# A change to a kernel

A Trainium2 kernel in Tile. Each change is traced through the code before it is run; then its result is given, and at the end why.

## The inputs

From the reference program:

~~~python
D_MODEL = 1024
BATCH = 1
SEQ = 1024
DEPTH = 1
CHUNK = 64
Q_BLOCK = 128
SB_HEADS = 8
SB_HEAD_DIM = 64
SB_WIDTH = SB_HEADS * SB_HEAD_DIM
HG_HEADS = 4
HG_HEAD_DIM = 128
HG_WIDTH = HG_HEADS * HG_HEAD_DIM
N_BRANCH = 2
D_FF = 4 * D_MODEL
IN_COLS = 3 * SB_WIDTH + 4 * HG_WIDTH + N_BRANCH * D_MODEL
EPS = 1e-6
kernel_name = "hybrid_stickbreak_hgrn2_gated_merge"
_drawn_inputs = setup_inputs
def setup_inputs(seed: int = 0) -> dict:
    key = jax.random.key(seed)
    ks = jax.random.split(key, 14)
    f32 = jnp.float32
    def nrm(k, shape, fan_in):
        return jax.random.normal(k, shape, f32) * (fan_in ** -0.5)
    return {
        "x": jax.random.normal(ks[0], (BATCH, SEQ, D_MODEL), f32),
        "norm1_g": 1.0 + 0.05 * jax.random.normal(ks[1], (DEPTH, D_MODEL), f32),
        "w_in": nrm(ks[2], (DEPTH, D_MODEL, IN_COLS), D_MODEL),
        "b_gate": 0.05 * jax.random.normal(ks[3], (DEPTH, N_BRANCH * D_MODEL), f32),
        "lb_logits": 0.5 * jax.random.normal(ks[4], (DEPTH + 1, HG_WIDTH), f32),
        "hg_norm_g": 1.0 + 0.05 * jax.random.normal(ks[5], (DEPTH, HG_WIDTH), f32),
        "w_o_sb": nrm(ks[6], (DEPTH, SB_WIDTH, D_MODEL), SB_WIDTH),
        "w_o_hg": nrm(ks[7], (DEPTH, HG_WIDTH, D_MODEL), HG_WIDTH),
        "w_out": nrm(ks[8], (DEPTH, D_MODEL, D_MODEL), D_MODEL),
        "norm2_g": 1.0 + 0.05 * jax.random.normal(ks[9], (DEPTH, D_MODEL), f32),
        "w_ff1": nrm(ks[10], (DEPTH, D_MODEL, D_FF), D_MODEL),
        "w_ff2": nrm(ks[11], (DEPTH, D_FF, D_MODEL), D_FF),
        "final_g": 1.0 + 0.05 * jax.random.normal(ks[12], (D_MODEL,), f32),
    }
def setup_inputs(seed=0):
    import zlib
    import numpy as np
    out = dict(_drawn_inputs(seed))
    spreads = {}
    factors = {'b_gate': 6.422, 'lb_logits': 2.921, 'hg_norm_g': 3.533}
    for name, (base, spread) in spreads.items():
        noise = np.random.default_rng([zlib.crc32(name.encode()), seed]).standard_normal(out[name].shape)
        drawn = base * np.exp(spread * noise) if base else spread * noise
        out[name] = __import__('jax').numpy.asarray(drawn.astype(out[name].dtype))
    for name, factor in factors.items():
        out[name] = (out[name] * factor).astype(out[name].dtype)
    return out
~~~

## The kernel

This version passes the check below. Parts that the changes do not touch are left out, as marked.

~~~python
# ... lines 1 to 5 stand in the diff
from concourse._compat import with_exitstack
from concourse.masks import make_identity, make_upper_triangular
F32 = mybir.dt.float32
F32R = mybir.dt.float32r
I32 = mybir.dt.int32
U8 = mybir.dt.uint8
AF = mybir.ActivationFunctionType
# ... lines 13 to 16 left out
P = 128
T = 1024
D = 1024
NT = T // P
KT = D // P
SBW = 512
HGW = 512
NHS = 8
DHS = 64
# ... lines 26 to 30 left out
C_F, C_I, C_QH, C_GH = 1536, 2048, 2560, 3072
C_GA, C_GB = 3584, 4608
# ... lines 33 to 50 left out
):
    nc = tc.nc
    X = x[0]
    OUT = out[0]
    W_IN, W_OSB, W_OHG, W_OUT = w_in[0], w_o_sb[0], w_o_hg[0], w_out[0]
# ... lines 56 to 60 left out
    spool = ctx.enter_context(tc.tile_pool(name="slots", bufs=N_FULL))
    hpool = ctx.enter_context(tc.tile_pool(name="halves", bufs=N_HALF))
    wpool = ctx.enter_context(tc.tile_pool(name="wts", bufs=2))
    psum = ctx.enter_context(tc.tile_pool(name="psum", bufs=8, space=PSUM))
    def slot(name, dt=F32):
        return spool.tile([P, 1024], dt, tag="s", name=name)
# ... lines 67 to 70 left out
    def bank(name):
        return psum.tile([P, 512], F32, tag="p", name=name)
    scratch = ctx.enter_context(
        tc.tile_pool(name="scratch", bufs=1, space=bass.MemoryType.DRAM)
    )
    def dram(name, shape):
        return scratch.tile(shape, F32, tag=name, name=name)
# ... lines 78 to 84 left out
    def after(ins, earlier):
        if earlier is not None and earlier.ins is not ins.ins:
            tc.add_manual_dep(ins.ins, earlier.ins.name, NOSYNC, reason="issue order")
        return ins
    def open_block(name):
        cur[0] = name
        lane = lanes[name]
        lane.gates = (lane.last,)
        if name == "main":
            lane.ends.append(lane.last)
        else:
            ends = lanes["main"].ends
            lane.gates += tuple(ends[-AHEAD : len(ends) - AHEAD + 1])
# ... lines 98 to 108 left out
    def load(dst, src):
        last_load[0] = after(nc.sync.dma_start(dst, src), last_load[0])
# ... lines 111 to 128 left out
    def hi_lo(h, l, src):
        hi_copy(h, src)
        return lo_sub(l, src, h)
    def mul(out, a, b):
        return nc.vector.tensor_tensor(out=out, in0=a, in1=b, op=ALU.mult)
# ... lines 134 to 141 left out
    def halves():
        return ((i, slice(i * 512, (i + 1) * 512)) for i in range(2))
# ... lines 144 to 147 left out
        for _ in range(n):
# ... lines 149 to 167 left out
    def load_vectors(i, j):
        prow[i] = slot_n(f"prow{i}", P)[:, 0:P]
        r0 = 0
        for src, n in vectors[i:j]:
            load(prow[i][r0 : r0 + n, :], src.rearrange("(a b) -> a b", b=P))
            r0 += n
    def turn_vectors(i, j):
        c0, n = (sum(n for _, n in v) for v in (vectors[:i], vectors[i:j]))
# ... lines 176 to 236 left out
    class Acts:
# ... lines 238 to 246 left out
        def mov(self, kt, half):
# ... lines 248 to 254 left out
    def norm_transpose(acts, half, b0, n, between=None):
# ... lines 256 to 264 left out
        ahead = 6 if between else 0
# ... lines 266 to 289 left out
    class Quads:
# ... lines 291 to 295 left out
        def fill(self, q, b0, src, name):
# ... lines 297 to 316 left out
        def split(self, i, kp, src, pr=0, n=4):
            if (i, kp) not in self.hl:
                self.hl[i, kp] = tuple(slot(f"sq{n_}{i}{kp}", F32R) for n_ in "hl")
            h, l = (self.part(t, pr, n) for t in self.hl[i, kp])
            self.last_lo = hi_lo(h, l, self.part(src, pr, n))
        def sums(self, pr, n, first=True, then=True):
# ... lines 323 to 354 left out
        def form(self, i, k, c0=0, n=512):
# ... lines 356 to 358 left out
    class Unit:
        late = False
        roomy = ()
# ... lines 362 to 369 left out
        def load(self, upto=None):
            self.raw = self.raw or []
            for i, dmas in list(enumerate(self.pieces))[len(self.raw) : upto]:
                if i in self.roomy:
                    r = slot(f"{self.name}r{i}")
                else:
                    r = wpool.tile([P, 1024], F32, tag="raw", name=f"{self.name}r{i}")
                for lo_c, n, src in dmas:
                    kt = src.shape[1]
                    dst = r.rearrange("p (k c) -> p k c", k=kt)
                    load(dst[:, :, lo_c : lo_c + n], src)
                self.raw.append(r)
        def split(self, upto=None):
# ... lines 383 to 389 left out
                    h = wpool.tile([P, 1024], F32R, tag="whi", name=f"{self.name}h{i}")
                    l = wpool.tile([P, 1024], F32R, tag="wlo", name=f"{self.name}l{i}")
# ... lines 392 to 403 left out
        for mat, c0, n in parts:
# ... lines 405 to 415 left out
        def add(self, units, body):
            self.jobs.append((units, body))
            return len(self.jobs)
# ... lines 419 to 456 left out
        def advance(self, n, upto):
            for _ in range(n):
                if self.pos >= upto or not self.step():
                    return
        def finish(self, upto):
            while self.pos < upto:
                if not self.step():
                    return
    st = Stream()
    def three(ps, wh, wl, xh, xl, first, last, goes_on=False):
        matmul(ps, wh, xh, start=first, stop=False, skip_group_check=goes_on)
        matmul(ps, wh, xl, start=False, stop=False, skip_group_check=goes_on)
        matmul(ps, wl, xh, start=False, stop=last, skip_group_check=goes_on)
    def proj_half(ps, hl, mov, nk, half, wcol=lambda k: k * P, ts=slice(0, 512)):
        wh, wl = hl
        for kt in range(nk):
            c = wcol(kt)
            xh, xl = (t[:, ts] for t in mov(kt, half))
            three(ps, wh[:, c : c + P], wl[:, c : c + P], xh, xl, kt == 0, kt == nk - 1)
            if kt % 2 == 1:
                yield
# ... lines 478 to 484 left out
        return st.add([u for _, u, _ in group], body)
    def token_steps(name, unit, acts, tbs, epilogue, n):
        pk = 1024 // n
        for tb in tbs:
            ps = bank(f"{name}_{tb}")[:, 0:n]
            for kt in range(KT):
                sh, sl = acts.stat(kt, tb)
                wh, wl = unit.hl[kt // pk]
# ... lines 493 to 525 left out
    def first_norms(tbs):
        (l, lc), (r, rc) = halves()
        means = half_means(tbs)
        for tb in tbs:
            first = tb == tbs[0]
# ... lines 531 to 552 left out
    vt, qk, osb = {}, {}, {}
# ... lines 554 to 567 left out
    def v_moves():
# ... lines 569 to 578 left out
        while v_stored:
# ... lines 580 to 583 left out
            end = vd[(tb + 1) * P : (tb + 1) * P + 1].rearrange("o (h d) -> d (o h)", d=DHS)
# ... lines 585 to 605 left out
    class FirstUnit(Unit):
        def load(self, upto=None):
            if self.raw is None:
                r = wpool.tile([P, 1024], F32, tag="raw", name=f"{self.name}r0")
                dst = r.rearrange("p (k c) -> p k c", k=KT)
                for ks in (slice(0, 4), slice(4, 8)):
                    for c, n, src in self.pieces[0]:
                        load(dst[:, ks, c : c + n], src[:, ks])
                self.raw = [r]
                self.hl = [
                    tuple(
                        wpool.tile([P, 1024], F32R, tag=n, name=f"{self.name}{n}")
                        for n in ("whi", "wlo")
                    )
                ]
        def split(self, part=None):
            if part is None:
                return
            cs = slice(part * 512, (part + 1) * 512)
            (h, l), r = self.hl[0], self.raw[0]
            hi_lo(h[:, cs], l[:, cs], r[:, cs])
    def first_job():
# ... lines 628 to 630 left out
        u_v.roomy = range(4)
        open_banks = {}
        def v_part(tb, kt, hi=True, lo=True):
# ... lines 634 to 636 left out
            sh, sl = xn.stat(kt, tb)
            wh, wl = (w[:, kt % 2 * 512 : (kt % 2 + 1) * 512] for w in u_v.hl[kt // 2])
# ... lines 639 to 653 left out
        def body():
# ... lines 655 to 678 left out
    turn_lo, scored = [None], [None]
# ... lines 680 to 685 left out
        for s0 in range(0, nk, step):
# ... lines 687 to 723 left out
    def turn(h, qb, between):
# ... lines 725 to 738 left out
        tiles = wTt[h, qc]
# ... lines 740 to 743 left out
        order = list(enumerate(tiles))
        for i, (th, tl) in order[::-1] if qb == NT - 1 else order:
# ... lines 746 to 752 left out
            for kb in range(n):
                s0 = (4 * i + kb) * P
# ... lines 755 to 762 left out
    to_come, od = {}, {}
    def values(h, qc):
        open_block("main")
        tiles = wTt.pop((h, qc))
# ... lines 767 to 780 left out
        for b in range(2):
            qb = 2 * qc + b
            kept = nc.scalar.activation(
                osb[h][:, qb * P : (qb + 1) * P], po[:, b * P : (b + 1) * P], AF.Identity,
                bias=v_end[:, qb, h : h + 1],
# ... lines 786 to 792 left out
    def keep_attended(queue=nc.scalar, behind=None):
# ... lines 794 to 800 left out
    hg_sum, hg_level = [None], [None]
# ... lines 802 to 805 left out
    def f_epilogue(h):
        def ep(ps, half):
# ... lines 808 to 810 left out
            nc.scalar.activation(as_half(pp, half), ps, AF.Sigmoid)
            nc.vector.tensor_scalar(
                out=k, in0=k, scalar1=oml[:, h : h + 1], scalar2=None, op0=ALU.mult
            )
            nc.vector.tensor_scalar(
# ... lines 816 to 819 left out
                op0=ALU.mult,
# ... lines 821 to 823 left out
    class ByParts(Unit):
        def split(self, upto=None):
            self.load()
            if self.hl is None:
                self.hl = []
            if upto is not None:
                Unit.split(self, upto)
    val_t, stored = {}, []
    u_i = wide_unit("wi", W_IN, C_I, HGW)
    u_i.__class__ = ByParts
    def turn_values(behind):
        while stored:
            t, vd = stored.pop()
# ... lines 837 to 839 left out
    def i_job():
        unit = u_i
        def ep(ps, tb):
            pair = tb // 2
            if tb % 2 == 0:
                val_t[pair] = slot(f"v{pair}")
            cs = slice(tb % 2 * 512, (tb % 2 + 1) * 512)
            turn_values(nc.scalar.copy(val_t[pair][:, cs], ps))
            if tb >= NT // 2 and tb % 2:
                vd = dram(f"vd{tb}", [P, 1024])
                nc.scalar.dma_start(vd, val_t[pair])
                stored.append((val_t[pair], vd))
        return st.add([unit], lambda: token_steps("pji", unit, xn, (*range(4, NT), *range(4)), ep, n=HGW))
    def silu_epilogue(h, key):
        def ep(ps, half):
# ... lines 855 to 861 stand in the diff
                return
            mul(t, ps, t)
        return ep
    j_f, j_q = {}, {}
    def f_job(h):
        u = cols_unit(f"wf{h}", [(W_IN, C_F + h * P, P)])
        j_f[h] = proj_jobs([(f"pjf{h}", u, f_epilogue(h))], xn)
    def q_job(h):
        u = cols_unit(f"wq{h}", [(W_IN, C_QH + h * P, P)])
        j_q[h] = proj_jobs([(f"pjq{h}", u, silu_epilogue(h, "q"))], xn)
# ... lines 872 to 874 left out
    def make_masks():
# ... lines 876 to 880 left out
        after(nc.vector.tensor_tensor(out=m_gt, in0=m_x, in1=m_s, op=ALU.is_gt), bounded[0])
        nc.vector.tensor_tensor(out=m_x, in0=m_x, in1=m_s, op=ALU.bitwise_xor)
        def add_mask(l, m_if, *ops):
# ... lines 884 to 886 left out
            for op in ops or (ALU.mult,):
# ... lines 888 to 891 left out
                masks.append(m)
        add_mask(0, m_gt)
        for l in range(1, 5):
            add_mask(l, m_gt, ALU.mult, ALU.is_gt)
# ... lines 896 to 899 left out
    def hg_levels(h):
        dec, k, q = (hg[h, n] for n in ("pp", "k", "q"))
        sc = hg[h, "sc"] = slot(f"sc{h}")
        def crossed(t, side, H, c=None, last=False):
            n = (512 if c is None else P) // (2 * H)
            step = 512 if H > 16 else 512 - H if side else 512 + H
# ... lines 906 to 957 left out
        def lay_half(l, S, half):
            H = 1 << l
            side = 1 if l > 4 else 1 - half
# ... lines 961 to 974 left out
        def diagonal(sums, behind=None):
# ... lines 976 to 978 left out
        for _, cs in halves():
# ... lines 980 to 985 left out
        for l in range(7):
            H = 1 << l
            n = T // (2 * H)
            if l < 2:
                sums = sums_of(pairs)
# ... lines 991 to 1024 left out
    def hg_tail(h):
# ... lines 1026 to 1034 left out
        for half in range(2):
# ... lines 1036 to 1044 left out
        for half in range(2):
# ... lines 1046 to 1050 left out
            for j in range(4 - half):
# ... lines 1052 to 1056 left out
                else:
                    hg_sum[0] = nc.vector.scalar_tensor_tensor(
# ... lines 1059 to 1062 left out
                        op0=ALU.mult,
                        op1=ALU.add,
                    )
        yield
        ons = []
        for half in range(2):
            open_block("main")
            po = bank(f"pho{h}_{half}")
            ssq = small.tile([P, 4], F32, tag="ssq4", name=f"hss{h}_{half}")
            on = slot_n(f"hon{h}_{half}", 512)
            for j in range(4):
                c = 4 * half + j
                cs, js = slice(c * P, (c + 1) * P), slice(j * P, (j + 1) * P)
# ... lines 1076 to 1078 left out
            for j in range(4):
                js = slice(j * P, (j + 1) * P)
                nc.scalar.activation(on[:, js], po[:, js], AF.Square, accum_out=ssq[:, j : j + 1])
            rstd = inv_rms(ssq, 4, 1.0 / P, f"hn{h}_{half}")
            mul(chunks(on), chunks(po), rstd.unsqueeze(2).to_broadcast([P, 4, P]))
            ons.append(on)
            yield
        for half, cs in halves():
            open_block("main")
            pot = bank(f"pot{h}_{half}")
            for j in range(4):
                js = slice(j * P, (j + 1) * P)
                transpose(pot[:, js], ons[half][:, js])
            nc.scalar.activation(
                as_half(on_t[:, cs], half), of_half(pot, half), AF.Copy,
                scale=prm[:, HGN + h : HGN + h + 1],
            )
            yield
        ohg[h] = on_t
    class Split:
        def __init__(self, name):
            self.name = name
            self.t = {}
        def put(self, i, src, behind=None):
            h, l = slot(f"{self.name}h{i}", F32R), slot(f"{self.name}l{i}", F32R)
            after(hi_lo(h, l, src), behind)
            self.t[i] = (h, l)
        def mov(self, kt, half):
# ... lines 1107 to 1113 stand in the diff
    def add(out, a, b):
        return nc.vector.tensor_tensor(out=out, in0=a, in1=b, op=ALU.add)
    def sub(out, a, b):
        return nc.vector.tensor_tensor(out=out, in0=a, in1=b, op=ALU.subtract)
    NG = KT + 2
    pd = [dram(f"pd{cb}", [P, 2, 512]) for cb in range(NG)]
    gd = [dram(f"gd{cb}", [P, 512]) for cb in range(NG)]
    yd = [dram(f"yd{cb}", [P, 2, 512]) for cb in range(KT)]
    tws = dram("tw", [512, 4, 512])
    tw = {i: tws[:, i - 1, :] for i in range(1, 5)}
    fd = {m: [dram(f"fd{m}{kp}", [P, 2, 512]) for kp in range(2)] for m in ("1", "2", "3", "4", "a")}
    def out_block(i, j):
        return W_OUT[i * 512 : (i + 1) * 512, j * 512 : (j + 1) * 512]
    def out_weight_sums():
        b11, b12, b21, b22 = (out_block(i, j) for i in range(2) for j in range(2))
        plain = ((1, b11), (3, b12), (2, b22), (4, b21))
        summed = ((1, b12), (3, b22), (2, tw[1]), (4, tw[2]))
        for op, ways in ((ALU.bypass, plain), (ALU.add, summed)):
            for i, src in ways:
                for r in range(4):
                    rs = slice(r * P, (r + 1) * P)
                    after(nc.gpsimd.dma_start(tw[i][rs], src[rs], accum_op=op), scored[0])
                    yield
    def gate_bias(which, cb):
        return prm[:, BG + which * KT + cb : BG + which * KT + cb + 1]
    def gate_cols(which, cb):
        if cb < KT:
            c0 = (C_GA, C_GB)[which] + cb * P
        else:
            c0 = C_GH + (2 * (cb - KT) + which) * P
        return slice(c0, c0 + P)
    class RawUnit(Unit):
        late = True
        turned = 0
        def __init__(self, cb):
# ... lines 1149 to 1153 left out
            if cb < KT:
                self.roomy = (1,)
        def split(self):
            if self.hl is not None:
                return
            self.load()
            ra, rb = self.raw
            h, l = (
                wpool.tile([P, 1024], F32R, tag=t, name=f"{self.name}{t}") for t in ("whi", "wlo")
            )
            hi_lo(h, l, ra)
            self.hl = [(h, l)]
        def split_t(self, behind=None, upto=3):
            ra, rb = self.raw
            while self.turned < upto:
                self.turned += 1
                if self.turned == 1:
                    after(sub(rb, ra, rb), behind)
                elif self.turned == 2:
                    after(sub(rb[:, 512:], rb[:, 512:], rb[:, 0:512]), behind)
                else:
                    t = slot(f"{self.name}t", F32R)
                    self.hl.append((t[:, 0:512], t[:, 512:]))
                    after(hi_lo(*self.hl[1], rb[:, 512:]), behind)
    raw_units = [RawUnit(cb) for cb in range(NG)]
    def raw_job(cb):
        u = raw_units[cb]
        def steps_of(ps, wt, w0, half_, k0, start):
            wh, wl = u.hl[wt]
            for k in range(4):
                c = (w0 + k) * P
                xh, xl = xn.mov(k0 + k, half_)
                three(
# ... lines 1187 to 1203 stand in the diff
            u.split_t()
# ... lines 1205 to 1211 stand in the diff
            yield from steps_of(ps, 0, 4, 0, 4, False)
            if cb < KT:
                nc.scalar.activation(g1, ps, AF.Sigmoid, bias=gate_bias(0, cb))
            else:
# ... lines 1216 to 1319 stand in the diff
        def load(self):
            cb = self.cb
            self.raw = [
                wpool.tile([P, 1024], F32, tag="raw", name=f"wg{cb}r{i}") for i in range(2)
            ]
            for i, s_, which in ((0, 0, 0), (0, 1, 1), (1, 1, 1)):
                load(
                    self.raw[i][:, s_ * 512 : (s_ + 1) * 512].rearrange("p (k c) -> p k c", k=4),
                    W_IN[i * 512 : (i + 1) * 512, gate_cols(which, cb)].rearrange(
                        "(k p) c -> p k c", p=P
                    ),
                )
            if cb >= KT:
                return
            self.wo = half(f"wor{cb}")
            load(
                self.wo.rearrange("p (k c) -> p k c", k=4),
                W_OHG[:, cb * P : (cb + 1) * P].rearrange("(k p) c -> p k c", p=P),
            )
        def load_sums(self):
# ... lines 1340 to 1342 left out
            if cb >= KT:
                load_g1(cb)
                return
            self.y = slot(f"yr{cb}")
            load(self.y.rearrange("p (k t) -> p k t", k=2), yd[cb])
        def split(self, behind=None):
            cb = self.cb
# ... lines 1350 to 1357 stand in the diff
                else wpool.tile([P, 1024], F32R, tag=t, name=f"{t}g{cb}")
                for t in ("whi", "wlo")
            )
            after(hi_lo(h, l, r1), behind)
            self.w = {6: (h[:, s0], l[:, s0]), 3: (h[:, s1], l[:, s1])}
            sub(r0[:, s1], r1[:, s1], r0[:, s1])
            h, l = (slot(f"tg{n}{cb}", F32R) for n in "hl")
            after(hi_lo(h, l, r0), behind)
            self.w.update({5: (h[:, s0], l[:, s0]), 7: (h[:, s1], l[:, s1])})
            if cb >= KT:
                return
            h, l = (half(f"wo{n}{cb}", F32R) for n in "hl")
            hi_lo(h, l, self.wo)
            self.hg = h, l
        def product(self, i, ps, start):
            open_block("fill")
            wh, wl = self.w[i]
            for k in range(4):
                c = k % 2 * 512
                xh, xl = (t[:, c : c + 512] for t in forms[i, k // 2])
                ws = slice(k * P, (k + 1) * P)
                three(ps, wh[:, ws], wl[:, ws], xh, xl, start and k == 0, k == 3, True)
        def hg_product(self, i):
            open_block("fill")
            ps = bank(f"pyh{self.cb}_{i}")
# ... lines 1383 to 1395 stand in the diff
                if which == 1:
                    muls(u2_sum)
                a_hg.put(h, ohg[h], u2_sum)
            def muls(behind=None):
                for (_, cs), t in zip(halves(), (first, second)):
                    after(mul(ohg[h][:, cs], ohg[h][:, cs], t), behind)
            if which == 0:
                muls()
            owed_gated.append(rest)
        def x6(self):
            self.X = bank(f"gX{self.cb}")
            self.product(6, self.X, True)
            self.u2 = half(f"gu{self.cb}")
            self.u2_sum = add(self.u2, self.p[:, 0:512], self.X)
            while owed_lo:
                after(owed_lo.pop()(), self.u2_sum)
            while owed_gated:
                owed_gated.pop(0)(self.u2_sum)
        def y5(self):
            self.Y = bank(f"gY{self.cb}")
            self.product(5, self.Y, True)
        def x7(self):
            self.product(7, self.X, False)
# ... lines 1419 to 1426 stand in the diff
                self.gated(0, g1r[self.cb], self.p[:, 512:1024])
                return
            ps = self.hg_product(1)
            p1, p14, y = self.p[:, 0:512], self.p[:, 512:1024], self.y[:, 512:1024]
            mul(y, y, p14)
            mul(p1, p1, ps)
            add(y, y, p1)
            self.out(1, y)
        def y3(self):
            self.product(3, self.Y, False)
            add(self.u2, self.u2, self.Y)
            self.gate(self.u2, 1)
        def early_half(self):
            if self.cb >= KT:
                self.gated(1, self.u2, self.p[:, 0:512])
# ... lines 1442 to 1444 left out
            mul(self.u2, self.u2, ps)
            add(y, y, self.u2)
            self.out(0, y)
        def out(self, i, y):
            kp, j = self.cb // 2, self.cb % 2
            if i == 0:
# ... lines 1451 to 1454 left out
                owed_lo.append(lambda: self.late_form(lo_sub(l, y, h), y))
            if self.cb < 4:
                return
            def put(m, t):
                nc.gpsimd.dma_start(fd[m][kp - 2][:, j, :], t)
            a, b = gp[self.cb - 4].y, self.y
            a11, a21, a12, a22 = (t[:, c : c + 512] for t in (a, b) for c in (0, 512))
            if i == 1:
                s1 = half(f"fs1{self.cb}")
                sub(s1, a21, a22)
                put("a", a22)
                sub(a21, a11, a21)
                sub(a11, s1, a11)
                if self.cb == KT - 1:
                    last_form.update({"3": a21, "2": a11})
                else:
                    put("3", a21)
                    put("2", a11)
                put("1", s1)
# ... lines 1474 to 1481 left out
    gates_in = gp[KT:] + [gp[4 * i + j] for j in range(4) for i in range(2)]
    SB_HELD = {KT: 4}
    def next_pair(n, m, behind):
        n.split(behind)
# ... lines 1486 to 1488 left out
    def gates():
        for v, n, m in zip(gates_in, gates_in[1:] + [None], gates_in[2:] + [None] * 2):
            v.x6()
            v.y5()
            if n and v.cb:
                next_pair(n, m, v.u2_sum if v.cb < KT else None)
            elif not n:
# ... lines 1496 to 1507 stand in the diff
    hres = []
    hn = Quads()
    hsrc, hd = {}, {}
    g2b = [None]
    def norm2_token(tb):
        hsrc[tb] = slot(f"hn{tb}")
        parts = 2 if tb == NT - 1 else 1
        cuts = [slice(i * D // parts, (i + 1) * D // parts) for i in range(parts)]
        sums = []
        for i, cs in enumerate(cuts):
# ... lines 1518 to 1524 left out
            sums.append(ssq)
        r = inv_rms(sums, 1, 1.0 / D, f"n2_{tb}")
        yield
        for cs in cuts:
            turn_dve(
                nc.vector.scalar_tensor_tensor(
                    out=hsrc[tb][:, cs], in0=hres[tb][:, cs], scalar=r, in1=g2b[0][:, cs],
                    op0=ALU.mult, op1=ALU.mult,
                )
            )
        hd[tb] = dram(f"hd{tb}", [P, D])
        after(nc.gpsimd.dma_start(hd[tb], hres[tb]), last_power[0])
    def out_unit(name, src):
        pieces = [src[i * 256 : (i + 1) * 256, :].rearrange("(k p) c -> p k c", p=P) for i in range(2)]
        return Unit(f"wout{name}", [[(0, 512, t)] for t in pieces], wide=True)
    out_form = {"11": out_unit("11", out_block(0, 0))}
    merged = {}
    def out_operands(w=(), m=(), behind=False):
        for n in w:
            out_form[n] = out_unit(n, tw[int(n)] if len(n) == 1 else out_block(int(n[0]) - 1, int(n[1]) - 1))
            out_form[n].split()
        for n in m:
# ... lines 1547 to 1561 left out
            def split(raw=raw):
                for h, l, r in raw:
                    hi_lo(h, l, r)
# ... lines 1565 to 1567 left out
    def out_product(ps, a, w, tb, start):
        open_block("fill")
        for k in range(4):
            c = k % 2 * 512
            sh, sl = (t[:, c + tb * P : c + (tb + 1) * P] for t in merged[a][k // 2])
            wh, wl = (t[:, c : c + 512] for t in out_form[w].hl[k // 2])
# ... lines 1574 to 1654 left out
    class UpPair:
        def __init__(self, j):
            self.j = j
        def load(self):
            self.raw = []
            for i in range(2):
                if self.j < 3:
                    r = slot(f"w1_{self.j}r{i}")
                else:
                    r = wpool.tile([P, 1024], F32, tag="raw", name=f"w1_{self.j}r{i}")
                r = r.rearrange("p (k c) -> p k c", k=4)
                src = W_F1[i * 512 : (i + 1) * 512, self.j * 256 : (self.j + 1) * 256]
                load(r, src.rearrange("(k p) c -> p k c", p=P))
                self.raw.append(r)
        def split(self):
            self.split_b11()
            self.split_b2()
        def split_b11(self):
            j = self.j
            r0 = self.raw[0]
# ... lines 1675 to 1683 left out
        def split_b2(self):
            j, r1 = self.j, self.raw[1]
            d_h, d_l = (
                (
                    slot(f"{t}u{j}", F32R)
                    if j == 2
                    else wpool.tile([P, 1024], F32R, tag=t, name=f"{t}u{j}")
# ... lines 1691 to 1697 left out
        def sums(self):
            r0, r1 = self.raw
            b11, b12, b21, b22 = (r[:, :, c : c + P] for r in (r0, r1) for c in (0, P))
            first = sub(b11, b12, b11)
# ... lines 1702 to 1719 left out
        def product(self, i, ps, start, stop=False, c0=0, n=512, ks=range(4)):
            open_block("fill")
            wh, wl = self.w[i]
            for k in ks:
                xh, xl = hn.form(i, k, c0, n)
                three(
                    ps[:, c0 : c0 + n], wh[:, k], wl[:, k], xh, xl, start and k == 0, k == 3, True
                )
        def put(self, m, t, n=1):
            dst = ad[self.j // 2][:, m - 1 : m - 1 + n, self.j % 2, :]
            nc.sync.dma_start(dst, t.rearrange("p (m t) -> p m t", m=n))
        def w1(self, c0=0, n=512):
# ... lines 1732 to 1737 left out
        def w2(self, c0=0, n=512, ks=range(4)):
# ... lines 1739 to 1841 left out
    def half_ssq(tb, n, behind=None):
# ... lines 1843 to 1852 left out
        else:
            ins = nc.gpsimd.tensor_scalar(
# ... lines 1855 to 1858 left out
        cs = slice(c0, c0 + 256)
# ... lines 1860 to 1870 left out
        for n, cs in (
            (n, slice(h.start + p * 512 // parts, h.start + (p + 1) * 512 // parts))
            for p in range(parts)
            for n, h in halves()
            if n in sides
        ):
# ... lines 1877 to 1899 left out
        s_, raw = {}, {}
        for m, b0, b1, _ in GROUPS[gi]:
# ... lines 1902 to 1905 left out
                    t = wpool.tile([P, 1024], F32, tag="raw", name=f"w2_{i}{q}")
# ... lines 1907 to 1918 left out
    def down_split(i):
# ... lines 1920 to 1922 left out
        s_, raw = din.pop(i)
        ops[i] = []
        for n_, (m, b0, b1, sign) in enumerate(GROUPS[gi]):
            tag = f"{m}_{c}"
            src = raw[b0]
            if b1 is not None:
                src = raw["12" if m == 3 else b1]
                ins = (add if sign > 0 else sub)(src, raw[b0], raw[b1])
# ... lines 1931 to 1941 left out
            sh, sl = (two_rows(slot(f"s{n}{tag}", F32R)) for n in "hl")
            after(hi_lo(sh, sl, s_[m]), behind)
            ops[i].append((m, sh, sl, th, tl))
    def down_products(c, tb, m, sh, sl, th, tl, c0=0, n=512, first=0, last=NCH - 1):
# ... lines 1946 to 1948 left out
        ts_, cs = slice(tb * P, (tb + 1) * P), slice(c0, c0 + n)
# ... lines 1950 to 1954 left out
    def land(m, tb, part=slice(0, 512)):
        for q, sign in LANDS[m]:
            h = hres[2 * tb + int(q[0]) - 1]
            c0 = (int(q[1]) - 1) * 512
            cs = slice(c0 + part.start, c0 + part.stop)
            ins = (add if sign > 0 else sub)(h[:, cs], h[:, cs], pmb[m, tb][:, part])
        return ins
    def mlp_down():
        for i, (gi, c) in enumerate(steps):
# ... lines 1964 to 1974 left out
            else:
                for tb in range(3):
# ... lines 1977 to 1979 left out
                    if tb == 2:
                        y = slot(f"y{NT - 3}")
                        roots[NT - 3] = None, y
                        product = times_gain(NT - 3, 512, None)
# ... lines 1984 to 2013 left out
            if last and c < 4:
# ... lines 2015 to 2018 left out
                mul(hres[2 * c + 1][:, 0:512], hres[2 * c + 1][:, 0:512], gfb[0][:, 0:512])
# ... lines 2020 to 2033 left out
    open_block("main")
    keep_warm(1)
    norm_transpose(xn, 0, 0, 2, lambda: keep_warm(1))
    st.advance(4, 1)
    u_v.split(2)
    norm1((2, 3), half_means((2, 3)))
    lo_now()
    st.advance(3, 1)
    norm_transpose(xn, 0, 2, 2)
    u_v.split()
    st.advance(5, 1)
    norm1(range(4, NT))
    st.advance(8, 1)
    norm_transpose(xn, 1, 0, 4)
    st.advance(4, 1)
    turns["on"] = False
    turn_vectors(1, 6)
    lower_bounds()
    make_masks()
    st.advance(8, j_qk[0])
    scores(*items[0])
# ... lines 2055 to 2064 stand in the diff
            weights(*items[i + 1])
        if i + 2 < len(items):
            st.finish(j_qk[items[min(i + 4, len(items) - 1)][0]])
# ... lines 2068 to 2074 stand in the diff
        done = want
        before = ready.popleft() if ready else None
        def between():
            if before:
                values(*before)
        r = turn(*it, between)
        if i == len(items) - 2:
            attended[0] = turn_lo[0]
        if it[1] != NT - 1:
            between()
# ... lines 2085 to 2100 stand in the diff
            for g in (lev, tail):
                if g is tail and h == 1 and turned and going and st.pos < j_i:
                    continue
                turned = turned or g is tail
                if next(g, StopIteration) is not StopIteration:
                    going = True
                    owed += FILL[h]
                    st.advance(int(owed), upto)
# ... lines 2109 to 2115 stand in the diff
    first = pairs[:2]
    turns["on"], turns["act"], turns["dve"] = True, None, None
    out_start()
    g2b[0] = slot("g2b")
    load(g2b[0], norm2_g[0].partition_broadcast(P))
    sides = {}
    def norm_from(tb):
        sides[tb] = norm2_token(tb)
        next(sides[tb])
    def norm_to(tb):
        for _ in sides[tb]:
            pass
    for tb in range(NT):
# ... lines 2129 to 2132 left out
        if tb in (4, 6):
            turns["on"] = tb == 4
            hn.fill(0, tb - 4, hsrc, "hn")
# ... lines 2136 to 2138 left out
    first[0].w1(0, 256)
    hn.fill(1, 0, hsrc, "hn")
    first[0].w1(256, 256)
    norm_to(NT - 1)
    first[1].w1()
    hn.sums(0, 2, then=False)
    hn.fill(1, 2, hsrc, "hn")
    pairs[2].split_b11()
    first[0].w2()
    first[1].w2()
    for u in first:
        last_evac[0] = after(u.sum_hi(1), last_evac[0])
    hn.sums(2, 2, then=False)
    first[0].sum_lo(1)
    hn.sum_form(6)
    after(first[1].sum_lo(1), hn.last_lo)
    pairs[2].w1()
    for u in first:
        u.x6()
    first[0].sum_split(0)
# ... lines 2159 to 2166 left out
    hn.sums(0, 4, first=False)
# ... lines 2168 to 2178 left out
def kernel(**inputs):
# ... lines 2180 to 2186 left out
    for name in _INS:
        a = _np.ascontiguousarray(inputs[name])
        arrays[f"in_{name}_dram"] = a
        args.append(
            nc.dram_tensor(
# ... lines 2192 to 2194 left out
    for i, (shape, dtype) in enumerate(_OUTS):
        dt = _mybir.dt.from_np(_np.dtype(dtype))
        args.append(nc.dram_tensor(f"out_{i}_dram", shape, dt, kind="ExternalOutput").ap())
# ... lines 2198 to 2202 left out
~~~

## The check

Each version is built for the chip and then run in the instruction-level simulator with its race detector on. The run must end, and the outputs must be finite and agree with the reference within bounds. A version can fail by a data race, a semaphore race, a deadlock, NaN or inf, wrong values, a read of memory that it has not written, or a refusal by the build. The simulator fills memory that was never written with NaN and refuses most reads of bytes that still belong to an earlier tile. Tile gives a tile its slot at its first write; tiles of one tag take their slots in the order in which the code first writes them, while other ready work may be reordered; a deadlock over slots is found when the kernel is built.

## Change 1, to the kernel above

~~~diff
--- before.py
+++ after.py
@@ -1,5 +1,6 @@
 from collections import deque
 from contextlib import ExitStack
+from itertools import chain
 import concourse.bass as bass
 import concourse.tile as tile
 from concourse import mybir
@@ -855,7 +856,7 @@
             t = hg_slot(h, key, half)
             ps, t = of_half(ps, half), as_half(t, half)
             nc.scalar.activation(t, ps, AF.Sigmoid)
-            if h < 2:
+            if h < 1:
                 x = as_half(slot_n(f"qx{h}_{half}", 512), half)
                 nc.scalar.copy(x, ps)
                 owed_wlo.append(lambda: mul(t, x, t))
@@ -1107,7 +1108,7 @@
             h, l = self.t[kt]
             s = slice(half * 512, (half + 1) * 512)
             return h[:, s], l[:, s]
-    a_sb, a_hg = Split("asb"), Split("ahg")
+    a_hg = Split("ahg")
     mgs = Acts("ms")
     def half(name, dt=F32):
         return hpool.tile([P, 512], dt, tag="h", name=name)
@@ -1187,17 +1188,18 @@
                     ps, wh[:, c : c + P], wl[:, c : c + P], xh, xl, start and k == 0, k == 3, True
                 )
                 if k % 2 == 1:
+                    if cb == KT - 1:
+                        next(side[0], None)
                     yield
         def body():
             p1, p14, g1 = (half(f"{n}_{cb}") for n in ("p1", "p14", "g1"))
             ps, p4 = bank(f"pga{cb}"), bank(f"pgq{cb}")
-            if 6 <= cb < KT:
-                load_g1(cb - 6)
-            if 5 <= cb < KT:
-                sb_units[cb - 5].load()
             if 3 <= cb < KT - 1:
                 osb[cb - 3] = slot(f"osr{cb}")
                 load(osb[cb - 3], od[cb - 3])
+            if cb == KT - 1:
+                sb_load(SB_ORDER[0])
+                side.extend((sb_forms(), sum_forms()))
             yield from steps_of(ps, 0, 0, 0, 0, True)
             hi_behind[0] = nc.scalar.copy(p1, ps)
             nc.scalar.dma_start(pd[cb][:, 0, :], p1)
@@ -1205,7 +1207,7 @@
             st.prefetch()
             hi_behind[0] = None
             yield from steps_of(p4, 1, 0, 1, 4, True)
-            add(p14, p1, p4)
+            sub(p14, p4, p1)
             if cb == 3 or cb == KT - 1:
                 whole_input(1, int(cb == KT - 1))
             nc.gpsimd.dma_start(pd[cb][:, 1, :], p14)
@@ -1216,104 +1218,200 @@
                 nc.scalar.activation(g1, ps, AF.Sigmoid)
                 mul(g1, ps, g1)
             nc.scalar.dma_start(gd[cb], g1)
-            if 4 <= cb < KT:
-                a_sb.put(cb - 4, osb.pop(cb - 4))
         return st.add([u], body)
     side, g1r = [], {}
     def load_g1(cb):
         g1r[cb] = half(f"g1r{cb}")
         load(g1r[cb], gd[cb])
     forms, whole = {}, {}
-    WAIT = 7
     def whole_input(i, j):
         for kp in range(2):
             h, l = (t.bitcast(F32) for t in xn.t[i, 2 * j + kp])
             nc.gpsimd.dma_start(l, h, accum_op=ALU.add)
             whole[i, j, kp] = l
     def sum_forms():
-        raw = whole
-        def split(m, kp, src):
-            forms[m, kp] = tuple(slot(f"gs{n}{m}{kp}", F32R) for n in "hl")
-            hi_lo(*forms[m, kp], src)
+        def split(m, i, j):
+            for kp in range(2):
+                forms[m, kp] = tuple(slot(f"gs{n}{m}{kp}", F32R) for n in "hl")
+                hi_lo(*forms[m, kp], whole[i, j, kp])
+                yield
+        def add_up(i, j, i2, j2):
+            for kp in range(2):
+                nc.gpsimd.dma_start(whole[i, j, kp], whole[i2, j2, kp], accum_op=ALU.add)
+                yield
+        yield from add_up(1, 1, 1, 0)
         for j in range(2):
             whole_input(0, j)
-        yield from range(WAIT)
-        s1, s2 = {}, {}
-        for kp in range(2):
-            s1[kp] = slot(f"gs1{kp}")
-            ins = add(s1[kp], raw[1, 0, kp], raw[1, 1, kp])
-            if kp == 0:
-                after(ins, hg_sum[0])
             yield
-        for kp in range(2):
-            split(5, kp, s1[kp])
-            yield
-        for kp in range(2):
-            s2[kp] = slot(f"gs2{kp}")
-            sub(s2[kp], s1[kp], raw[0, 0, kp])
-            yield
-            split(6, kp, s2[kp])
-            yield
+        yield
+        yield from add_up(1, 0, 0, 0)
+        yield from split(5, 1, 1)
+        yield from add_up(0, 0, 1, 1)
+        yield
+        yield from split(7, 1, 0)
         gates_in[0].load()
         gates_in[0].load_sums()
-        for kp in range(2):
-            s3 = slot(f"gs3{kp}")
-            sub(s3, raw[0, 0, kp], raw[1, 0, kp])
-            split(7, kp, s3)
+        yield
+        yield from add_up(0, 1, 0, 0)
+        yield from split(6, 0, 0)
+        gates_in[0].split()
+        gates_in[1].load()
+        yield
+        yield
+        yield from split(3, 0, 1)
+    SB_ORDER = (1, 6, 5, 7, 3, 4, 2)
+    sb_raw, sb_w, sb_s, sb_bank, sb_sum = {}, {}, {}, {}, {}
+    tv13 = dram("tv13", [512, 512])
+    tv = {1: tv13[0:256], 3: tv13[256:512]}
+    tv.update({i: dram(f"tv{i}", [256, 512]) for i in (2, 4)})
+    def sb_block(i, j):
+        return W_OSB[i * 256 : (i + 1) * 256, j * 512 : (j + 1) * 512]
+    def sb_weight_sums():
+        for t, op, src in (
+            (1, ALU.bypass, sb_block(0, 0)),
+            (3, ALU.bypass, sb_block(0, 1)),
+            (1, ALU.add, sb_block(0, 1)),
+            (3, ALU.add, sb_block(1, 1)),
+            (2, ALU.bypass, tv[1]),
+            (2, ALU.add, sb_block(1, 1)),
+            (4, ALU.bypass, tv[2]),
+            (4, ALU.add, sb_block(1, 0)),
+        ):
+            after(nc.gpsimd.dma_start(tv[t], src, accum_op=op), scored[0])
             yield
-        gates_in[0].split()
-        for kp in range(2):
-            s4 = slot(f"gs4{kp}")
-            sub(s4, raw[0, 1, kp], s2[kp])
-            split(3, kp, s4)
-            yield
-        gates_in[1].load()
-    sb_units = []
-    def sb_job(cp):
-        src = W_OSB[:, cp * 256 : (cp + 1) * 256].rearrange("(k p) c -> p k c", p=P)
-        unit = Unit(f"wo0{cp}", [[(0, 256, src)]])
-        unit.roomy = (0,)
-        sb_units.append(unit)
+    def sb_load(m):
+        plain = {1: (0, 0), 2: (1, 0), 3: (1, 1)}
+        sums = {5: 1, 7: 3, 6: 2, 4: 4}
+        src = sb_block(*plain[m]) if m in plain else tv[sums[m]]
+        sb_raw[m] = wpool.tile([P, 1024], F32, tag="raw", name=f"wo{m}r")
+        load(
+            sb_raw[m].rearrange("p (k c) -> p k c", k=2),
+            src.rearrange("(k p) c -> p k c", p=P),
+        )
+    def sb_split(m):
+        sb_w[m] = tuple(
+            wpool.tile([P, 1024], F32R, tag=t, name=f"wo{m}{t}") for t in ("whi", "wlo")
+        )
+        hi_lo(*sb_w[m], sb_raw.pop(m))
+    def sb_form(m):
+        h, l = sb_s[m] = tuple(slot(f"as{n}{m}", F32R) for n in "hl")
+        if m in (2, 4):
+            c0 = 0 if m == 2 else 512
+            r = slot(f"asr{m}")
+            for kk in range(2):
+                load(r[:, kk * 512 : (kk + 1) * 512], od[2 + kk][:, c0 : c0 + 512])
+            hi_lo(h, l, r)
+            return
+        first, c0 = {1: (0, 0), 6: (0, 0), 5: (2, 512), 7: (0, 512), 3: (2, 0)}[m]
+        for kk in range(2):
+            cs = slice(kk * 512, (kk + 1) * 512)
+            hi_lo(h[:, cs], l[:, cs], osb[first + kk][:, c0 : c0 + 512])
+    def sb_forms():
+        l, r = (cs for _, cs in halves())
+        pairs_ = ((osb[0], osb[2]), (osb[1], osb[3]))
+        sb_load(SB_ORDER[1])
+        sb_form(1)
+        yield
+        for a, b in pairs_:
+            sub(b[:, r], a[:, r], b[:, r])
+        yield
+        for a, _ in pairs_:
+            sub(a[:, r], a[:, l], a[:, r])
+        yield
+        for a, b in pairs_:
+            sub(a[:, l], b[:, r], a[:, l])
+        yield
+        for a, b in pairs_:
+            add(b[:, l], b[:, l], a[:, l])
+        yield
+        sb_split(1)
+        yield
+    def sb_job(order):
+        def product(m, cp):
+            open_block("fill")
+            (wh, wl), (sh, sl) = sb_w[m], sb_s[m]
+            name = {3: "Y", 5: "Y", 2: "W"}.get(m, "X")
+            start = m in (1, 5, 2)
+            if start:
+                sb_bank[name, cp] = bank(f"pys{name}{cp}")
+            ps = sb_bank[name, cp]
+            for k in range(2):
+                c = k * 512 + cp * P
+                ks = slice(k * 512, (k + 1) * 512)
+                three(
+                    ps, wh[:, c : c + P], wl[:, c : c + P], sh[:, ks], sl[:, ks],
+                    start and k == 0, k == 1, True,
+                )
+            return ps
+        def kept(ps, name):
+            t = half(name)
+            nc.scalar.copy(t, ps)
+            return t
+        def stored(cb, i, t, queue):
+            queue.dma_start(yd[cb][:, i, :], t)
+        def gated(cb, t):
+            g = g1r.pop(cb)
+            mul(t, t, g)
+            stored(cb, 0, t, nc.gpsimd)
+        def end(m, cp, ps):
+            if m == 1:
+                sb_sum[cp] = slot(f"pu{cp}")
+                nc.scalar.copy(sb_sum[cp][:, 0:512], ps)
+            p1, u2 = (sb_sum[cp][:, cs] for _, cs in halves())
+            if m == 6:
+                nc.scalar.copy(u2, ps)
+            elif m == 7:
+                t = kept(ps, f"yt{cp}")
+                sub(t, sb_bank["Y", cp], t)
+                stored(cp + 4, 1, t, nc.gpsimd)
+                load_g1(cp + 4)
+            elif m == 3:
+                sub(u2, ps, u2)
+                gated(cp + 4, u2)
+            elif m == 4:
+                stored(cp, 1, kept(ps, f"yz{cp}"), nc.scalar)
+                load_g1(cp)
+            elif m == 2:
+                add(p1, p1, ps)
+                gated(cp, p1)
         def body():
-            if cp == 0:
-                side.append(sum_forms())
-            for j in range(2):
-                cb = 2 * cp + j
-                if 1 < cb + 1 < KT:
-                    load_g1(cb + 1)
-                g1 = g1r[cb]
-                for i, cs in halves():
-                    ps = bank(f"pys{cb}_{i}")
-                    for _ in proj_half(
-                        ps, unit.hl[0], a_sb.mov, 4, i, lambda k: k * 256 + j * P
-                    ):
-                        next(side[0], None)
-                        yield
-                    if i == 0:
-                        mul(g1, ps, g1)
-                        nc.gpsimd.dma_start(yd[cb][:, i, :], g1)
-                    else:
-                        y = half(f"ys{cb}")
-                        nc.scalar.copy(y, ps)
-                        nc.scalar.dma_start(yd[cb][:, i, :], y)
-        return st.add([unit], body)
+            if order[0] == SB_ORDER[0]:
+                for _ in side[0]:
+                    pass
+                side.pop(0)
+            for m in order:
+                n = SB_ORDER.index(m)
+                ahead = SB_ORDER[n + 1 : n + 3]
+                for cp in range(4):
+                    end(m, cp, product(m, cp))
+                    if cp == 0 and ahead:
+                        sb_split(ahead[0])
+                        if len(ahead) > 1:
+                            sb_load(ahead[1])
+                    if cp == 1 and ahead:
+                        sb_form(ahead[0])
+                    next(side[0], None)
+                    yield
+        made = Unit("sb", [])
+        made.late, made.hl = True, []
+        return st.add([made], body)
     for h in range(1, NHS):
         j_qk[h] = proj_jobs([qk_item(h)], xn)
-        if h == 2:
+        if h == 3:
             raw_job(KT)
-        if h == 4:
-            q_job(0)
+    q_job(0)
     f_job(0)
     f_job(1)
+    j_att = j_f[1]
     q_job(1)
+    j_i = i_job()
     f_job(2)
-    j_att = raw_job(KT + 1)
     q_job(2)
-    j_i = i_job()
+    raw_job(KT + 1)
     f_job(3)
     q_job(3)
     j_raw = [raw_job(cb) for cb in range(KT)]
-    j_sb = [sb_job(cp) for cp in range(4)]
+    j_sb = [sb_job(SB_ORDER[:-1]), sb_job(SB_ORDER[-1:])]
     class GatePair:
         def __init__(self, cb):
             self.cb = cb
@@ -1350,8 +1448,11 @@
             r0, r1 = self.raw
             s0, s1 = slice(0, 512), slice(512, 1024)
             first = behind if self is gates_in[3] else None
-            after(sub(r0[:, s0], r0[:, s1], r0[:, s0]), first)
-            sub(r1[:, s0], r1[:, s1], r0[:, s0])
+            after(sub(r0[:, s0], r0[:, s0], r0[:, s1]), first)
+            nc.vector.scalar_tensor_tensor(
+                out=r1[:, s0], in0=r0[:, s0], scalar=-1.0, in1=r1[:, s1],
+                op0=ALU.mult, op1=ALU.subtract,
+            )
             h, l = (
                 slot(f"{t}g{cb}", F32R)
                 if self is gates_in[0]
@@ -1383,13 +1484,17 @@
             for _ in proj_half(ps, self.hg, a_hg.mov, 4, i):
                 pass
             return ps
-        def gate(self, t, which):
+        def gate(self, t, which, sign=1.0):
             if self.cb < KT:
-                nc.scalar.activation(t, t, AF.Sigmoid, bias=gate_bias(which, self.cb))
+                nc.scalar.activation(
+                    t, t, AF.Sigmoid, bias=gate_bias(which, self.cb), scale=sign
+                )
             else:
                 s = half(f"gs{self.cb}")
-                nc.scalar.activation(s, t, AF.Sigmoid)
-                mul(t, t, s)
+                nc.scalar.activation(s, t, AF.Sigmoid, scale=sign)
+                nc.vector.scalar_tensor_tensor(
+                    out=t, in0=t, scalar=sign, in1=s, op0=ALU.mult, op1=ALU.mult
+                )
         def gated(self, which, first, second):
             h = 2 * (self.cb - KT) + which
             def rest(u2_sum):
@@ -1419,8 +1524,8 @@
             p1, p14 = self.p[:, 0:512], self.p[:, 512:1024]
             self.y_sum = add(p1, p1, self.Y)
             add(p1, p1, self.X)
-            add(p14, p14, self.X)
-            self.gate(p1, 1)
+            sub(p14, p14, self.X)
+            self.gate(p1, 1, -1.0)
             self.gate(p14, 0)
         def late_half(self):
             if self.cb >= KT:
@@ -1496,12 +1601,12 @@
                 out_form["11"].split(1)
                 last_lo[0] = v.u2_sum
                 out_form["11"].split()
-            st.advance(SB_HELD.get(v.cb, 0), j_sb[3])
+            st.advance(SB_HELD.get(v.cb, 0), j_sb[1])
             v.x7()
             if not v.cb:
                 next_pair(n, m, v.y_sum)
             v.late_half()
-            st.finish(j_sb[3])
+            st.finish(j_sb[1])
             v.y3()
             v.early_half()
         owed_lo.pop()()
@@ -2055,10 +2160,10 @@
     weights(*items[0])
     st.advance(4, j_qk[0])
     scores(*items[1])
-    n_fill = 9 * (NHS - 1 + 5) + 10
+    n_fill = 9 * (NHS - 1 + 3) + 3
     n_first = 4
     ready = deque()
-    wsums = out_weight_sums()
+    wsums = chain(out_weight_sums(), sb_weight_sums())
     done = 0
     for i, it in enumerate(items):
         if i + 1 < len(items):
@@ -2068,7 +2173,7 @@
             scores(*items[i + 2])
         if i < 2:
             v_moves()
-        if i % 2 == 1:
+        if i % 2 == 1 or i % 8 == 0:
             next(wsums, None)
         want = n_first + (i + 1) * (n_fill - n_first) // len(items)
         st.advance(want - done, j_att)
@@ -2085,16 +2190,16 @@
         if r:
             ready.append(r)
     st.finish(j_att)
-    st.advance(1, j_q[2])
+    st.advance(1, j_q[1])
     while ready:
         values(*ready.popleft())
     keep_attended(nc.sync)
-    FILL = (3.4, 2.0, 2.6, 2.6, 2.9)
+    FILL = (3.6, 2.5, 2.8, 2.8, 3.0)
     owed = 0.0
     for h in range(NHG + 1):
         lev = hg_levels(h) if h < NHG else iter(())
         tail = hg_tail(h - 1) if h > 0 else iter(())
-        upto = (j_i, j_raw[1], j_raw[6], j_sb[1], j_sb[2])[h]
+        upto = (j_i, j_raw[0], j_raw[5], j_sb[0], j_sb[0])[h]
         going, turned = True, False
         while going:
             going = False
@@ -2109,7 +2214,7 @@
                     owed -= int(owed)
         if h + 1 < NHG:
             st.finish(max(j_f[h + 1], j_q[h + 1]))
-    st.finish(j_sb[2])
+    st.finish(j_sb[0])
     for _ in side[0]:
         pass
     gates()
~~~

### Trace

1. The hunks, in order.
 - Import: `chain`.
 - `silu_epilogue`: the deferred branch is now `h < 1`.
 - `a_sb` is dropped; `a_hg` stays.
 - Raw job: `next(side[0], None)` at cb 7; `sb_load` and `side.extend` there; `p14 = p4 - p1`; `a_sb.put` and the early `load_g1` are gone.
 - `sum_forms`: SBUF-to-SBUF accumulating DMAs on `whole`, splits to tag "s".
 - New SB code: DRAM `tv*`, tags "raw", "whi", "wlo", "s", "h", and PSUM banks X, Y, W per cp.
 - Job order changes.
 - `GatePair.split`, `gate` and the `p14` line change signs.
 - `j_sb[3]` becomes `j_sb[1]`; `n_fill`, `wsums` and `FILL` change.

2. Does the gate algebra still hold? Now `form5 = X12+X22`, `form7 = X11+X12`, `form6 = X11+X12+X22`, and `form3` adds X21 to form6. The weights are `w5 = W11-W12`, `w6 = -(W11-W12)-W22`, `w7 = W22-W12`, `w3 = W22`. This is Winograd's scheme with the second token half negated. Products 5 and 6 each carry two flipped signs, so they cancel. The results for token half 1 come out as `-(p1+Y+X)` and `p4-p1-X`. `self.gate(p1, 1, -1.0)` and `sub(p14, p14, self.X)` supply exactly those. `scale=sign` acts before the bias, since the Trainium skill's ScalarE page gives `func(scale * in + bias)`. Closed.

3. Does the SB algebra hold? `tv1 = B11+B12`, `tv3 = B12+B22`, `tv2 = tv1+B22`, `tv4 = tv2+B21`. The four in-place steps leave b[r] = X12-X22, a[r] = X11-X12, a[l] = X12-X22-X11 and b[l] = X21+a[l]. `sb_form(1)` reads osb[0], osb[1] before they change, and forms 2 and 4 read the originals from `od`. X collects M1, M6, M7, M4 and Y collects M5, M3. Then `sub(t, sb_bank["Y", cp], t)` gives block 22, `sub(u2, ps, u2)` block 21, X at m=4 block 12, and `add(p1, p1, ps)` block 11. The destinations cp+4 and cp match. Each VectorE instruction here has at most one PSUM input. Closed.

4. Are the `whole` accumulations safe for later readers of `xn`? The raw jobs use half 0 (all k) and half 1 with k 4 to 7. `whole_input(1, 0)` at cb 3 touches half 1, k 0 to 3, after the q, f and i jobs. `whole_input(1, 1)` follows the last p4 product, and half 0 is touched only in `sum_forms`. Tile adds the waits. Closed.

5. Which call of `next` runs which part of `sum_forms`? At cb 7 `steps_of` runs three times with two yields each, so six nexts go to `sb_forms`, which has six yields. `sb_job` exhausts it and pops it. Each of the 24 (m, cp) steps then advances `sum_forms` once. Its yields are: `add_up` 2, the loop 2, one (5), `add_up` (7), `split(5)` (9), `add_up` (11), one (12), `split(7)` (14). So `gates_in[0].load()` runs at next 15. Then one (15), `add_up` (17), `split(6)` (19), so `gates_in[0].split()` runs at next 20. With four steps per m in the order 1, 6, 5, 7, 3, 4: step 15 is m=7, cp 2; step 17 is m=3, cp 0; step 18 is m=3, cp 1; step 20 is m=3, cp 3.

6. Tag "raw" of `wpool`, `bufs=2`, by hand. First trips: `wo1r` and `wo6r` take both slots; `sb_split(1)` in `sb_forms` frees one; step 1 splits 6 and loads 5; step 5 splits 5 and loads 7. Middle: step 9 splits 7 and loads 3; step 13 splits 3 and loads 4. At step 15 `GatePair.load` takes two raw tiles, `wg8r0` and `wg8r1`. Slot one is free; `wg8r1` needs `wo4r` released. `sb_split(4)` at step 17 releases it, reading a raw tile already loaded and taking the whi/wlo slots of m=7. That part closes.

7. At step 17, `ahead = SB_ORDER[5:7] = (4, 2)`, so `sb_load(ahead[1])` also loads `wo2r`, a third raw tile behind `wg8r0` and `wg8r1`. Its DMA can start only when one of those two is released. Who releases them? Only `gates_in[0].split` at step 20. `r1` is read by `hi_lo(h, l, r1)` and by `sub(r0[:, s1], r1[:, s1], r0[:, s1])`; `r0` is last read by `after(hi_lo(h, l, r0), behind)`.

8. Can `gates_in[0].split` run ahead of the waiting load? For `self is gates_in[0]` its h and l come from `slot(f"{t}g{cb}", F32R)`, tag "s", as do `tg{n}{cb}`. Tiles of tag "s" are first written in code order. Step 18 comes earlier and calls `sb_form(4)`, whose branch `if m in (2, 4)` does `r = slot(f"asr{m}")` and fills it with `load(r[:, kk * 512 ...], od[2 + kk]...)`. So `asr4`, tag "s", must get its first write before `whig8` gets its own.

9. Can the `asr4` load pass the `wo2r` load? `load` is `last_load[0] = after(nc.sync.dma_start(dst, src), last_load[0])`, and `after` adds a manual dependency. Every load is thus ordered behind the previous one, and step 18's load follows step 17's. It cannot pass.

10. The ring is closed: `load(wo2r)` waits for a raw slot held by `wg8r0` and `wg8r1`; their release waits for the hi/lo writes of `gates_in[0].split`; those "s" tiles wait for the first write of `asr4`; that load waits behind `load(wo2r)`. The number of "s" slots, left out, does not matter, because the hold is the order of first writes. Does another release exist? `wo4r` is already counted as freed: it leaves one slot, which `wg8r1` takes. Tag "raw" has two slots and both belong to unit 8. Could `wo2r` be placed before `wg8r1`? No: step 15 precedes step 17 in code, and the load chain fixes the same order. The in-place `sub(r0[:, s0], ...)` may run early, but releases nothing.

11. PSUM: X holds four banks from m=1 to m=4 and Y four from m=5 to m=3, which is all eight of `bufs=8` from step 12 until Y0 is read at step 17. A `hg_tail` bank requested in that window waits for fill work at step 17. Whether the fill lane may overtake depends on `AHEAD`, which is left out; this stays a possibility only.

12. Other places. `tv` sums are stepped by `wsums` at more items than before, and Tile tracks the DRAM tiles. The Trainium skill's DMA page puts accumulation on GpSimd, and `nc.gpsimd.dma_start(..., accum_op=op)` fits. `Unit("sb", [])` with `hl = []` has no pieces to load. `g1r.pop(cb)` follows `load_g1` from m=7 or m=4. Nothing here is met before step 10.

13. Weighing: the values come out right and the operands are legal. The ring over the raw slots, the sync load chain and the order of tag "s" is built from printed lines and does not depend on timing; the PSUM pressure is only possible. The forecast is a slot deadlock found at build.

Verdict before the run: it deadlocks (chance of passing: 17 in 100).

### Result

The version deadlocked.

~~~text
DeadlockException: Deadlock detected!
Tile wo2r_5484 (needed by I-5485, InstDMACopy from kernel.py::111) is waiting for a slot of tag 'raw' of pool 'wts' (bufs=2); all of that tag's slots are held by wg8r0_5449, wg8r1_5450.
If the tiles on a line above must be live at the same time, raise bufs= for their tag or give some of them another tag.
  line 2303, in kernel: with _tile.TileContext(nc) as tc:
~~~

## Trying a fix

Steps 6 to 10 of the trace already found it: `wo2r_5484` is the raw tile of step 7, and its holders `wg8r0_5449` and `wg8r1_5450` are the two tiles of step 6 that fill `bufs=2`. Unit 8 must load after `sb_split(2)` at SB step 21.

~~~diff
--- before.py
+++ after.py
@@ -1250,13 +1250,13 @@
         yield
         yield from split(7, 1, 0)
+        yield
+        yield from add_up(0, 1, 0, 0)
+        yield from split(6, 0, 0)
+        yield
         gates_in[0].load()
         gates_in[0].load_sums()
         yield
-        yield from add_up(0, 1, 0, 0)
-        yield from split(6, 0, 0)
         gates_in[0].split()
         gates_in[1].load()
-        yield
-        yield
         yield from split(3, 0, 1)
     SB_ORDER = (1, 6, 5, 7, 3, 4, 2)
~~~

`wg8r0` and `wg8r1` now come at `next` 21, after `sb_split(4)` and `sb_split(2)` have freed both raw slots, and unit 8 splits at `next` 22, after the loads of `asr4` and `asr2`. No tile is added, and those of tags "s" and "h" that move are taken later. The remaining risks are a hidden shortage of "s", "h" or PSUM slots, whose orders rest partly on left-out lines, and a value fault the deadlock masked. Chance of passing: 73 in 100.

The patched version passed the check.

The run confirms that the patched order breaks the ring, and the check finds no second fault; the patched version was not run on a chip. "Unit 8 must load after `sb_split(2)`" overstates: another tag for its raw tiles would break this ring too. The patch cures the fault for the check and keeps the whole change. It moves the load of unit 8 from `next` 15 to 21 and its split from `next` 20 to 22.

## Why change 1 failed

The rule that decides the case is the stated slot rule: a tile waits until a slot of its tag is released, and first writes within one tag keep code order. The manual order that `load` adds between loads ties the "raw" load of `wo2r` to the later "s" load of `asr4`, and so joins the two tags into one ring. Before the change, the SB units had `unit.roomy = (0,)`, so their raw tiles came from `slot`, tag "s". No SB weight load stood between the load and the split of `gates_in[0]` in tag "raw".

On a chip. The build stops while the instructions are being ordered, so no program exists and nothing reaches a chip.

The trace in hindsight. The forecast was right. Step 8 decided it, with steps 7 and 9. Recounted, these numbers hold: six yields in `sb_forms` against three `steps_of` of two yields, `gates_in[0].load()` at next 15, its split at next 20, `wo2r` at step 17. Step 11 left the eight-bank window open because `AHEAD` is left out; the patched version keeps the same X and Y banks and passed, so that doubt closes for the simulated order.

To carry over. When a change loads further tiles through a small shared tag, list which tiles hold the slots and what releases them, then check whether that release waits, by any path, on work that is itself ordered behind the waiting load. Here the path ran through the first-write order of another tag and the chain of loads.
